# A change to a kernel

A Trainium2 kernel in raw Bass. Each change is traced through the code before it is run; then its result is given, and at the end why.

## The inputs

From the reference program:

~~~python
D_MODEL = 1024
BATCH = 1
SEQ = 128
DEPTH = 1
DEC_BATCH = 1
DEC_SEQ = 256
PAST_LEN = 128
GRID_W = 64
POOL_WIDTH = 512
POOL_GROUPS = 4
POOL_GROUP_DIM = POOL_WIDTH // POOL_GROUPS
POOL_WINDOWS = (2, 4, 8, 16)
MLSTM_HEADS = 4
MLSTM_HEAD_DIM = 128
MLSTM_WIDTH = MLSTM_HEADS * MLSTM_HEAD_DIM
MIX_WIDTH = POOL_WIDTH + MLSTM_WIDTH
N_DIR = 2
GATE_COLS = N_DIR * 2 * MLSTM_HEADS
IN_COLS = POOL_WIDTH + 4 * MLSTM_WIDTH + GATE_COLS
CHUNK = 64
N_EXPERTS = 64
TOP_K = 6
N_EXPERT_GROUPS = 8
TOPK_GROUPS = 4
EXPERT_DIM = 256
SHARED_DIM = 256
ROUTED_SCALE = 2.5
N_MOD = 6
EPS = 1e-6
kernel_name = "hybrid_pool_mlstm_moe_flow_step"
_drawn_inputs = setup_inputs
def setup_inputs(seed: int = 0) -> dict:
    key = jax.random.key(seed)
    ks = jax.random.split(key, 26)
    D = D_MODEL
    H, Dh = MLSTM_HEADS, MLSTM_HEAD_DIM
    def nrm(k, shape, s):
        return jax.random.normal(k, shape, jnp.float32) * s
    def gain(k):
        return 1.0 + nrm(k, (DEPTH, D), 0.05)
    b_i = nrm(ks[0], (DEPTH, N_DIR, 1, H), 0.1)
    b_f = 3.0 + 3.0 * jax.random.uniform(ks[1], (DEPTH, N_DIR, 1, H), jnp.float32)
    return {
        "x_prompt": nrm(ks[2], (BATCH, SEQ, D), 1.0),
        "x_sample": nrm(ks[3], (DEC_BATCH, DEC_SEQ, D), 1.0),
        "state_C": nrm(ks[4], (DEC_BATCH, DEPTH, N_DIR, H, Dh, Dh), 0.3),
        "state_n": nrm(ks[5], (DEC_BATCH, DEPTH, N_DIR, H, Dh), 0.3),
        "state_m": nrm(ks[6], (DEC_BATCH, DEPTH, N_DIR, H), 1.0),
        "c": nrm(ks[7], (DEC_BATCH, D), 1.0),
        "c_ctx": nrm(ks[8], (D,), 1.0),
        "w_ada": nrm(ks[9], (DEPTH, D, N_MOD * D), 0.5 * D ** -0.5),
        "b_ada": nrm(ks[10], (DEPTH, N_MOD * D), 0.1),
        "g_pre_mix": gain(ks[11]),
        "w_in": nrm(ks[12], (DEPTH, D, IN_COLS), D ** -0.5),
        "b_gate": jnp.concatenate([b_i, b_f], axis=2),
        "w_pool": nrm(ks[13], (DEPTH, POOL_GROUPS, POOL_GROUP_DIM, POOL_GROUP_DIM), POOL_GROUP_DIM ** -0.5),
        "pool_scale": 1.0 + nrm(ks[14], (DEPTH, POOL_WIDTH), 0.1),
        "w_out": nrm(ks[15], (DEPTH, MIX_WIDTH, D), MIX_WIDTH ** -0.5),
        "g_post_mix": gain(ks[16]),
        "g_pre_ffn": gain(ks[17]),
        "w_router": nrm(ks[18], (DEPTH, D, N_EXPERTS), D ** -0.5),
        "b_router": nrm(ks[19], (DEPTH, N_EXPERTS), 0.01),
        "w_expert_gu": nrm(ks[20], (DEPTH, N_EXPERTS, D, 2 * EXPERT_DIM), D ** -0.5),
        "w_expert_down": nrm(ks[21], (DEPTH, N_EXPERTS, EXPERT_DIM, D), EXPERT_DIM ** -0.5),
        "w_shared_gu": nrm(ks[22], (DEPTH, D, 2 * SHARED_DIM), D ** -0.5),
        "w_shared_down": nrm(ks[23], (DEPTH, SHARED_DIM, D), SHARED_DIM ** -0.5),
        "g_post_ffn": gain(ks[24]),
    }
def setup_inputs(seed=0):
    import zlib
    import numpy as np
    out = dict(_drawn_inputs(seed))
    spreads = {}
    factors = {'g_post_ffn': 4.048}
    for name, (base, spread) in spreads.items():
        noise = np.random.default_rng([zlib.crc32(name.encode()), seed]).standard_normal(out[name].shape)
        drawn = base * np.exp(spread * noise) if base else spread * noise
        out[name] = __import__('jax').numpy.asarray(drawn.astype(out[name].dtype))
    for name, factor in factors.items():
        out[name] = (out[name] * factor).astype(out[name].dtype)
    return out
~~~

## The kernel

This version passes the check below. Parts that the changes do not touch are left out, as marked.

~~~python
from contextlib import ExitStack
import numpy as np
import concourse.bass as bass
from concourse import mybir
P = 128
D = 1024
NC = D // P
T_CTX, T_LAT = 128, 256
T = T_CTX + T_LAT
NT = T // P
GRID_W = 64
WINDOWS = (2, 4, 8, 16)
# ... lines 13 to 28 left out
SLOTS = 5
PSLOTS = 4
RING = 8
BATCH = 4
FIXED = 6
# ... lines 34 to 42 left out
def blocks_of(rank):
    if rank < FIXED:
        return 2
    return 3 if rank < FIXED + TRIPLES else 1 if rank >= FIRST_SINGLE else 2
def plan():
    three = list(range(FIXED, FIXED + TRIPLES))
    two = list(range(FIXED + TRIPLES, FIRST_SINGLE))
# ... lines 50 to 54 left out
    groups = [[(r, 2) for r in range(f, f + 2)] for f in range(0, FIXED, 2)]
# ... lines 56 to 62 left out
    assert not three and not two and not one and len(groups) == FIXED // 2 + total
    out = []
    for g in groups:
        first, made = 0, []
        for r, n in g:
            assert n == blocks_of(r)
            made.append((r, first, n))
            first += n
        assert first == 4
        out.append(made)
    return out
PLAN = plan()
GROUPS = len(PLAN)
LOADS = [r for g in PLAN for r, _, _ in g]
BATCHES = [[0, 1, 2]] + [list(range(k, min(k + BATCH, GROUPS))) for k in range(3, GROUPS, BATCH)]
NB = len(BATCHES)
BATCH_OF = [(b, j) for b, groups in enumerate(BATCHES) for j in range(len(groups))]
ENDS = [groups[-1] + 1 for groups in BATCHES]
assert FIXED == 2 * len(BATCHES[0]) and SLOTS <= FIXED and sorted(LOADS) == list(range(NE)) and LOADS[:FIXED] == list(range(FIXED))
# ... lines 82 to 97 left out
def shape_constants():
# ... lines 99 to 109 left out
    c[:, C_KEY:C_END] = -np.arange(NE) + LIFT * (np.arange(NE) < FIXED)
# ... lines 111 to 117 left out
def pool_constants():
    c = np.zeros((P, len(WINDOWS), T_CTX + 2 * T_LAT), np.float32)
    for g, w in enumerate(WINDOWS):
# ... lines 121 to 125 left out
    def __init__(self, engine, semaphore, count=0):
        self.engine, self.semaphore, self.count = engine, semaphore, count
# ... lines 128 to 135 left out
def build_layer(nc, t_in, t_out):
    with ExitStack() as ctx:
# ... lines 138 to 150 left out
        def sem(name):
            return ctx.enter_context(nc.semaphore(name))
        w_gu, w_dn, w_lo, tail = [], [], [], []
        for s in range(PSLOTS):
            w_lo.append(at(f"w_lo{s}", [P, NC, 2 * F], cursor[0], F32R))
            w_gu.append(place(f"w_gu{s}", [P, NC, 2 * F]))
# ... lines 157 to 159 left out
        assert NB % 2 == 1
# ... lines 161 to 188 left out
        items = at("items", [P, 8], cursor[0] + 1920)
# ... lines 190 to 197 left out
        w_gu.append(at("w_gu4", [P, NC, 2 * F], Z + 24576))
        w_dn.append(at("w_dn4", [P, 2, D], Z + 40960))
        assert cursor[0] <= nc.sbuf_usable_end, (cursor[0], nc.sbuf_usable_end)
# ... lines 201 to 272 left out
        own_key = at("own_key", [NE, NE], BC + 22784)
        beaten = at("beaten", [NE, NE], BC + 23040)
        ranked = at("ranked", [NE, NE], BC + 23296)
        diag_s = at("diag_s", [NE, NE], BC + 23552)
        sum_sq = small[:, 0:3]
        rstd = small[:, 3:6]
        den = small[:, 6:9]
        rden = small[:, 9:12]
        wsum = small[:, 12:15]
        m0 = small[0:36, 15:16]
        b_gate = small[0:36, 16:18]
        pool_scale = small[:, 18:22]
        ct = small[:, 22:38].rearrange("p (m c) -> p m c", m=2)
        eps = small[:, 38:39]
        sum_sq2 = small[:, 40:43]
        rstd2 = small[:, 43:46]
        psum = ctx.enter_context(nc.psum_tensor("psum", [P, 8 * 512], F32))
        def bank(b, a=0, z=512):
            return psum[:, 512 * b + a:512 * b + z]
        x_in, ct_in, const_in = sem("x_in"), sem("ct_in"), sem("const_in")
        rows_in, gate_in, pool_in = sem("rows_in"), sem("gate_in"), sem("pool_in")
        state_in, router_in, grow2_in = sem("state_in"), sem("router_in"), sem("grow2_in")
        gu_in = [sem(f"gu_in{s}") for s in range(SLOTS)]
        dn_in = [sem(f"dn_in{s}") for s in range(SLOTS)]
        gu_used = [sem(f"gu_used{s}") for s in range(SLOTS)]
        dn_used = [sem(f"dn_used{s}") for s in range(SLOTS)]
        out_sem, m_out = sem("out_sem"), sem("m_out")
        dve_own, act_own = sem("dve_own"), sem("act_own")
        q_in, sel_ready, ada_part, ada_summed = sem("q_in"), sem("sel_ready"), sem("ada_part"), sem("ada_summed")
        zeroed, sc_ready, sq_ready, xn_ready = sem("zeroed"), sem("sc_ready"), sem("sq_ready"), sem("xn_ready")
        mod_ready, modT_done, modT_ready = sem("mod_ready"), sem("modT_done"), sem("modT_ready")
        mod_a_ready, h1_act, h1_dve = sem("mod_a_ready"), sem("h1_act"), sem("h1_dve")
        wgp_ready, gates_done, z_done, z_act, z_dve = (
            sem("wgp_ready"), sem("gates_done"), sem("z_done"), sem("z_act"), sem("z_dve"))
        abs_ready, soft_ready, scans_ready, w_ready, nat_ready = (
            sem("abs_ready"), sem("soft_ready"), sem("scans_ready"), sem("w_ready"), sem("nat_ready"))
        gT_done, gT_ready, em_ready, ktok_done, ktok_ready = (
            sem("gT_done"), sem("gT_ready"), sem("em_ready"), sem("ktok_done"), sem("ktok_ready"))
        w_hi_ready, w_lo_ready, half_used = sem("w_hi_ready"), sem("w_lo_ready"), sem("half_used")
        th_ready, tl_ready, mhi_ready = sem("th_ready"), sem("tl_ready"), sem("mhi_ready")
        dT_done, dT_ready, yp_done, yp_ready = sem("dT_done"), sem("dT_ready"), sem("yp_done"), sem("yp_ready")
        st_done, nm_done, masked, e_ready, p_ready = (
            sem("st_done"), sem("nm_done"), sem("masked"), sem("e_ready"), sem("p_ready"))
        pv_read, state_done = sem("pv_read"), sem("state_done")
        pv_done, nd_ready, unit_ready, kw_ready, c_ready = (
            sem("pv_done"), sem("nd_ready"), sem("unit_ready"), sem("kw_ready"), sem("c_ready"))
        yml_ready, mT_done, mT_ready, mods_out, mods_final = (
            sem("yml_ready"), sem("mT_done"), sem("mT_ready"), sem("mods_out"), sem("mods_final"))
        bc_in = [sem("bc_ctx_in"), sem("bc_lat_in")]
        wo_done, msq, tn_ready, x1_ready, xsq, hp_ready, hi_ready, lo_ready = (
            sem("wo_done"), sem("msq"), sem("tn_ready"), sem("x1_ready"), sem("xsq"), sem("hp_ready"),
            sem("hi_ready"), sem("lo_ready"))
        h2T_done, h2T_ready = sem("h2T_done"), sem("h2T_ready")
        logit_done, prob_ready, emask_ready, pos_done, item_ready, tab_done, tab_ready = (
            sem("logit_done"), sem("prob_ready"), sem("emask_ready"), sem("pos_done"), sem("item_ready"),
            sem("tab_done"), sem("tab_ready"))
        beaten_ready, rank_done, order_item_ready, order_done, order_ready = (
            sem("beaten_ready"), sem("rank_done"), sem("order_item_ready"), sem("order_done"), sem("order_ready"))
        sh_gu_done = sem("sh_gu_done")
        silu_ready, a_ready, aT_done, actT_ready = (
            sem("silu_ready"), sem("a_ready"), sem("aT_done"), sem("actT_ready"))
        f_done, f_added = sem("f_done"), sem("f_added")
        oh_ready, slots_done, wsl_ready = sem("oh_ready"), sem("slots_done"), sem("wsl_ready")
        hgT_done, hgT_ready, ident_ready = sem("hgT_done"), sem("hgT_ready"), sem("ident_ready")
        iota_ready, x_saved, x_back = sem("iota_ready"), sem("x_saved"), sem("x_back")
        ohT_ready, yhi_ready, y_ready = sem("ohT_ready"), sem("yhi_ready"), sem("y_ready")
        grow2_ready, gate_out, gate_rows_in, total_done, fsq, y_out = (
            sem("grow2_ready"), sem("gate_out"), sem("gate_rows_in"), sem("total_done"),
            sem("fsq"), sem("y_out"))
# ... lines 342 to 344 left out
            engine.dma_start(mod_dram[m, first:end, :].rearrange("i (j x) -> j i x", j=4), modrow[m:m + 97:32, first:end, :])\
                .then_inc(semaphore, 16)
        def row_from_dram(engine, dst, m, first, semaphore):
            engine.dma_start(dst, mod_dram[m:m + 1, first:first + 2, :].rearrange("m i x -> m (i x)").broadcast_to([P, D]))\
                .then_inc(semaphore, 16)
        w_ada = t_in["w_ada"][0].rearrange("(p c) n -> p c n", c=NC)
        w_in = t_in["w_in"][0].rearrange("(c p) n -> p c n", p=P)
        w_out = t_in["w_out"][0].rearrange("(c p) n -> p c n", p=P)
        w_sgu = t_in["w_shared_gu"][0].rearrange("(p c) n -> p c n", c=NC)
        w_sdn = t_in["w_shared_down"][0].rearrange("(p j) n -> p j n", j=2)
        w_egu = t_in["w_expert_gu"][0].rearrange("e (p c) n -> e p c n", c=NC)
        w_edn = t_in["w_expert_down"][0].rearrange("e (p j) n -> e p j n", j=2)
        COL = {"u": 0, "q": MW, "k": 2 * MW, "v": 3 * MW, "o": 4 * MW}
        order = ["a0", "a1", "a2", "a3", "q", "a4", "a5", "k", "v", "a6", "a7", "o", "u", "a8", "a9",
                 "w0", "w1", "a10", "a11", "s"]
        chunk = {name: i for i, name in enumerate(order)}
        PRE = len(order) // PSLOTS
        assert len(order) % PSLOTS == 0 and chunk["s"] % PSLOTS == PSLOTS - 1
        def pre(s):
# ... lines 364 to 371 stand in the diff
                return w_ada[:, :, 512 * i:512 * (i + 1)]
            if name[0] == "w":
                i = int(name[1:])
                return w_out[:, :, 512 * i:512 * (i + 1)]
            if name == "s":
                return w_sgu
            return w_in[:, :, COL[name]:COL[name] + MW]
        def dn_base(s):
            return 1 if s == PSLOTS - 1 else 0
        z_units = ([("q", i) for i in range(H)] + [("k", i) for i in range(H)] + [("v", i) for i in range(NT)]
                   + [("o", i) for i in range(NT)] + [("u", i) for i in range(NT)])
        by_act = [n for n, (w, _) in enumerate(z_units) if w in "qko"]
        by_dve = [n for n, (w, _) in enumerate(z_units) if w in "vu"]
        ends = {n: w for n, (w, _) in enumerate(z_units) if n + 1 == len(z_units) or z_units[n + 1][0] != w}
        def wait_chunk(engine, name):
            engine.wait_ge(gu_used[chunk[name] % PSLOTS], chunk[name] // PSLOTS + 1)
        def wait_unit(engine, n):
            if n in ends:
                wait_chunk(engine, ends[n])
# ... lines 391 to 398 left out
        SPLIT = [(w, half) for w in ("q", "k", "v", "o", "u", "w0", "w1") for half in range(2)]
        PARTS = ((0, 2), (2, 4), (4, 8))
        def half_free(engine, k):
            if k >= 2:
                w, half = SPLIT[k - 2]
                if half == 0:
# ... lines 405 to 407 left out
        def low(engine, k):
            w, half = SPLIT[k]
            s = chunk[w] % PSLOTS
            cs = slice(4 * half, 4 * half + 4)
            engine.wait_ge(w_hi_ready, k + 1)
            engine.tensor_tensor(w_lo[s][:, cs, :], w_gu[s][:, cs, :], w_hi[half][:, :, :].bitcast(F32), ALU.subtract)\
# ... lines 414 to 420 left out
        def natural(d, tile):
            if d == 0:
                return slice(P * tile, P * tile + P)
            first = T_CTX - 1 if tile == 0 else T - 1 - P * (tile - 1)
            last = first - P
            return slice(first, last if last >= 0 else None, -1)
        def blocks(d):
            return [(0, 0), (1, 1), (1, 2) if d == 0 else (2, 1), (2, 2)]
        def products(t, n):
            h, d = divmod(n, 2)
            row = H * d + h
            if n >= 1:
                t.wait_ge(c_ready, n)
            for i in range(1, NT):
                ins = t.matmul(bank(7, DV * (i - 1), DV * i), qT[:, h, P * i:P * i + P], c0n[:, row, :],
                               start=True, stop=True)
            t.wait_ge(kw_ready, n + 1)
            t.matmul(bank(7, 2 * DV, 3 * DV), kw[n % 2][:, :], v1[:, 0, h, :], start=True, stop=True).then_inc(state_done, 1)
            t.wait_ge(p_ready, n + 1)
            if n >= 1:
                t.wait_ge(pv_read, 2 * n)
            pt = p_t[n % 2]
            bl = blocks(d)
            for qs in range(NT):
                mine = [b for b in range(4) if bl[b][1] == qs]
                for b in mine:
                    ins = t.matmul(bank(6, DV * qs, DV * (qs + 1)), pt[:, b, :], v1[:, bl[b][0], h, :],
# ... lines 448 to 455 stand in the diff
        assert all(len(groups) == BATCH for groups in BATCHES[1:])
        def chunks_of(k):
            b, j = BATCH_OF[k]
            if b == NB - 1 or (b == 0 and j == 0):
                return []
            return [(b + 1, c) for c in (range(4 * j - 4, 4 * j) if b == 0 else (2 * j, 2 * j + 1))]
        unit = [{(c, j): NC * j + c for c in range(NC) for j in range(3)},
                {(c, j): BATCH * c + j for c in range(NC) for j in range(BATCH)}]
        for b in range(1, NB - 1):
            unit.append({(2 * j + u, g): unit[b][4 * u + g, j] for j in range(BATCH) for u in range(2)
                         for g in range(len(BATCHES[b + 1]))})
        bits = hgT[:, :, :].rearrange("p (a b c d e) q -> p a b c d e q", a=2, b=2, c=2, d=2, e=2)
        def columns_of(b, c):
            first = unit[b][c, 0]
            steps = [unit[b][c, g] - first for g in (1, 2)]
            assert all(unit[b][c, g] == first + sum(d for n, d in enumerate(steps) if g >> n & 1)
                       for g in range(len(BATCHES[b])))
            if len(BATCHES[b]) == 3:
                return hgT[:, :, :].rearrange("p (g c) q -> p c g q", c=NC)[:, c, 0:3, :], False
            at_bit = [slice(None) if 1 << (4 - n) in steps else first >> (4 - n) & 1 for n in range(5)]
# ... lines 476 to 481 left out
        def _(sp):
            for i in range(NT):
                src = t_in["x_prompt"][0] if i == 0 else t_in["x_sample"][0, P * (i - 1):P * i, :]
                sp.dma_start(x[:, i, :], src).then_inc(x_in, 16)
            a7, o = chunk["a7"], chunk["o"]
            for name in order[:a7] + ["o", "a7"] + order[o + 1:]:
                i = chunk[name]
                s = i % PSLOTS
                if i >= PSLOTS:
                    sp.wait_ge(gu_used[s], i // PSLOTS)
                if name == "q":
                    sp.dma_start(w_gu[s][:, 0:NC // 2, :], chunk_source(name)[:, 0:NC // 2, :]).then_inc(q_in, 16)
                    sp.dma_start(w_gu[s][:, NC // 2:NC, :], chunk_source(name)[:, NC // 2:NC, :]).then_inc(gu_in[s], 16)
                    continue
                sp.dma_start(w_gu[s][:, :, :], chunk_source(name)).then_inc(gu_in[s], 16)
                if name == "s":
                    wait_chunk(sp, "w1")
                    sp.dma_start(w_dn[s][:, :, :], w_sdn).then_inc(dn_in[s], 16)
            for e in (0, 1, 2, 4, 3):
                if e < PSLOTS:
                    sp.wait_ge(gu_used[e], PRE)
                else:
                    sp.wait_ge(out_sem, 32)
                    sp.wait_ge(xsq, NT)
# ... lines 506 to 512 stand in the diff
            for k in range(GROUPS):
# ... lines 514 to 524 stand in the diff
                    sp.dma_start(w_dn[late][:, :, :], w_edn[late]).then_inc(dn_in[late], 16)
                for n, e in chosen_e.items():
                    s = n % SLOTS
                    sp.wait_ge(dn_used[s], n // SLOTS + dn_base(s))
                    sp.dma_start(w_dn[s][:, :, :], (w_edn[e:e + 1] if LOADS[n] < FIXED else w_edn[bass.ds(e, 1)]).rearrange("e p j n -> p (e j) n"))\
                        .then_inc(dn_in[s], 16)
            sp.wait_ge(hgT_done, NC * NB)
            sp.wait_ge(slots_done, GROUPS)
            sp.wait_ge(tab_ready, 1)
            sp.dma_start(x[:, :, :], x_dram).then_inc(x_back, 16)
            n_pairs = sp.value_load(table_e[0:1, N_TAB:N_TAB + 1], min_val=0, max_val=OVER_PAIRS)
            def over_pair(jj, q):
# ... lines 537 to 546 stand in the diff
                over_pair(0, 0)
            with sp.Else():
                sp.nop()
            with sp.If(n_pairs > 1):
                over_pair(0, 1)
                with sp.Fori(1, OVER_PAIRS // 2) as jj:
                    for q in range(2):
                        with sp.If(jj * 2 + q < n_pairs):
                            over_pair(jj, q)
                        with sp.Else():
                            sp.nop()
            with sp.Else():
                sp.nop()
            for i in range(NT):
                sp.wait_ge(y_out, i + 1)
                dst = t_out[0][0] if i == 0 else t_out[1][0, P * (i - 1):P * i, :]
                sp.dma_start(dst, x[:, i, :]).then_inc(out_sem, 16)
            sp.wait_ge(out_sem, 16 * (NT + 2))
            sp.wait_ge(m_out, 32)
        @block.scalar
        def _(a):
            own = Chain(a, act_own)
            a.wait_ge(zeroed, 1)
            for m, name in enumerate(("c_ctx", "c")):
                src = (t_in["c_ctx"] if m == 0 else t_in["c"][0]).rearrange("(p c) -> p c", c=NC)
                a.dma_start(ct[:, m, :], src).then_inc(ct_in, 16)
# ... lines 573 to 580 left out
            def high(k):
                w, half = SPLIT[k]
# ... lines 583 to 585 left out
                else:
                    a.wait_ge(gu_in[i % PSLOTS], 16 * (i // PSLOTS + 1))
                half_free(a, k)
                a.activation(w_hi[half][:, :, :], w_gu[i % PSLOTS][:, 4 * half:4 * half + 4, :], ACT.Copy)\
                    .then_inc(w_hi_ready, 1)
            high(0)
            def shifted(c):
                for m, (lo, hi) in enumerate(((0, T_CTX), (T_CTX, T))):
# ... lines 594 to 690 left out
            def exponentials(n):
# ... lines 692 to 700 left out
                for b, (ks, qs) in enumerate(blocks(d)):
                    src = em[d][:, qs, :] if ks == qs else bank(4 + d, P * qs, P * qs + P)
                    ins = a.activation(e_t[n % 2][:, b, :], src, ACT.Exp, bias=gT[:, 0, ks, row:row + 1])
# ... lines 704 to 731 left out
            def h2T_evac(i):
                for half in range(2):
                    a.wait_ge(h2T_done, 2 * i + half + 1)
                    a.activation(hT[:, 4 * half:4 * half + 4, P * i:P * i + P],
                                 bank(2 * i + half).rearrange("p (c t) -> p c t", c=4), ACT.Copy).then_inc(h2T_ready, 1)
# ... lines 737 to 763 left out
            h2T_evac(2)
            a.wait_ge(logit_done, 1)
            a.activation(s_prob[:, :, :], bank(6, 0, NT * NE).rearrange("p (i e) -> p i e", i=NT), ACT.Sigmoid)\
                .then_inc(prob_ready, 1)
            def actT_evac(count, dst):
                a.wait_ge(aT_done, count)
                a.activation(dst[:, :, :], bank(7, 0, F).rearrange("p (j s) -> p j s", j=2), ACT.Copy)\
                    .then_inc(actT_ready, 1)
            for i in range(NT):
                if i:
                    sh_silu(i)
                actT_evac(i + 1, actT_s)
            def hgT_evac(b, c):
                width = P * len(BATCHES[b])
                dst, high_first = columns_of(b, c)
                src = bank(c % 2, 0, width)
                if width == BATCH * P:
                    src = src.rearrange("p (h l q) -> p h l q" if high_first else "p (h l q) -> p l h q", h=2, l=2)
                else:
                    src = src.rearrange("p (g q) -> p g q", q=P)
# ... lines 784 to 794 stand in the diff
            a.wait_ge(gate_out, 32)
            for k in range(GROUPS):
                s_last, loads = load_wait(first_load[k + 1] - 1)
                chunks = chunks_of(k)
                gate(k, s_last, loads)
                for b, c in chunks[:4]:
                    hgT_evac(b, c)
                actT_evac(k + (NT + 1), actT)
                y_high(s_last, loads)
                for b, c in chunks[4:]:
# ... lines 805 to 811 stand in the diff
                        .then_inc(hgT_ready, 1)
                gate(p, 2 * q + 1, loads)
                actT_evac(p + (NT + 1), actT)
                y_high(2 * q + 1, loads)
            a.wait_ge(tab_ready, 1)
            n_pairs = a.value_load(table_e[0:1, N_TAB:N_TAB + 1], min_val=0, max_val=OVER_PAIRS)
            with a.If(n_pairs > 0):
                over(0, 0)
            with a.Else():
                a.nop()
            with a.If(n_pairs > 1):
                over(0, 1)
                with a.Fori(1, OVER_PAIRS // 2) as jj:
                    for q in range(2):
                        with a.If(jj * 2 + q < n_pairs):
                            over(jj, q)
                        with a.Else():
                            a.nop()
            with a.Else():
# ... lines 831 to 839 left out
        def _(v):
# ... lines 841 to 879 left out
            def shifted(c):
                for m, (lo, hi) in enumerate(((0, T_CTX), (T_CTX, T))):
# ... lines 882 to 896 left out
            def ada_sums(i, c_first=0, c_end=NC):
# ... lines 898 to 900 left out
                if c_first == 0:
                    v.wait_ge(gu_in[s], 16 * (n // PSLOTS + 1))
# ... lines 903 to 914 left out
                for c in range(c_first, c_end):
                    for m in range(2):
                        part = bank((4 if i == 4 else 6) + m)
                        out, w, k = part if c < NC - 1 else ada_acc[i][:, m, :], w_gu[s][:, c, :], scT[:, c, m:m + 1]
# ... lines 919 to 925 left out
                        ins.then_inc(*((gu_used[s], 1) if (c, m) == (NC - 1, 1) else (ada_part, 1)))
            v.wait_ge(gate_in, 16 * 5)
            for d in range(2):
                for g in range(2):
                    here = slice(64 * g + 32 * d, 64 * g + 32 * d + H)
                    there = slice(8 * d + 4 * g, 8 * d + 4 * g + H)
# ... lines 932 to 937 left out
            for b, dst in enumerate((g_in, g_lf)):
# ... lines 939 to 963 left out
            for n, rows in enumerate((g_u, g_b, g_t)):
# ... lines 965 to 1143 left out
            def f_first(i):
                for n in range(2):
                    if (i, n) != (NT - 1, 1):
                        v.wait_ge(f_done, 2 * i + n + 1)
                    else:
                        v.wait_ge(dn_used[PSLOTS - 1], 1)
# ... lines 1150 to 1169 left out
            own.link(v.tensor_reduce(items[0:NE, 0:1], own_key[:, :], AX.X, ALU.add))
            v.tensor_scalar(beaten[:, :], key[0:NE, :], items[0:NE, 0:1], None, ALU.is_lt).then_inc(beaten_ready, 1)
            def slots_of(e, weights, rows, column, first, width, after=None):
                own.add(v.tensor_copy(weights[:, :, 2 + 2 * column:4 + 2 * column],
                                      comb2[:, :, bass.ds(e, 1), :].rearrange("p i o w -> p i (o w)")))
                for i in range(NT):
                    dst = rows[:, i, first:first + width]
                    if after is None:
                        ins = v.tensor_scalar(dst, iota[:, 0:width], posm[:, i, bass.ds(e, 1)], None, ALU.is_equal)
                    else:
                        ins = v.tensor_scalar(dst, iota[:, 0:width], after, posm[:, i, bass.ds(e, 1)], ALU.add, ALU.is_equal)
# ... lines 1181 to 1183 left out
            def make_onehot(b, j):
# ... lines 1185 to 1188 left out
                for column, (r, first, n) in enumerate(PLAN[k]):
                    e = r if r < FIXED else v.value_load(table_e[0:1, r:r + 1], min_val=0, max_val=NE - 1)
# ... lines 1191 to 1196 left out
            def make_onehot_over(jj, q):
                for half in range(2):
                    item = jj * 4 + (2 * q + half)
                    e = v.value_load(table_e[0:1, bass.ds(item + NE, 1)], min_val=0, max_val=NE - 1)
                    ins = slots_of(e, token_w[:, 0, 0, :, :], onehot_over, half, CAP * half, CAP, rank0[:, bass.ds(item, 1)])
                    if half == 0:
                        own.add(ins)
                ins.then_inc(oh_ready, 1)
            def tokens_of(made, j, ring, parts):
# ... lines 1206 to 1208 left out
                for column, (first, end) in enumerate(parts):
                    q = slice(first, end)
# ... lines 1211 to 1231 left out
            own.link(v.tensor_reduce(items[0:NE, 1:2], ranked[:, :], AX.X, ALU.add))
            v.tensor_scalar(diag_s[:, :], ident[0:NE, 0:NE], items[0:NE, 1:2], None, ALU.mult).then_inc(order_item_ready, 1)
# ... lines 1234 to 1237 left out
            own.link(v.tensor_scalar(part[:, :], ranks_of, float(FIXED + TRIPLES), float(BLOCK), ALU.is_lt, ALU.mult))
            own.link(v.tensor_tensor(alloc[:, :], alloc[:, :], part[:, :], ALU.add))
            own.link(v.tensor_scalar(part[:, :], ranks_of, float(FIXED), -float(BLOCK), ALU.is_lt, ALU.mult))
# ... lines 1241 to 1247 left out
            def over_items():
# ... lines 1249 to 1258 left out
                own.link(v.tensor_reduce(items[:, 0:1], match2[:, :, :].rearrange("p r e -> p (r e)"), AX.X, ALU.add))
# ... lines 1260 to 1262 left out
                own.link(v.tensor_reduce(items[:, 1:2], match2[:, :, :].rearrange("p r e -> p (r e)"), AX.X, ALU.add))
                own.link(v.tensor_scalar(items[:, 1:2], items[:, 1:2], FAR, None, ALU.add))
                own.add(v.tensor_scalar(diag_e[:, :], ident[:, 0:N_OVER + 2], items[:, 0:1], None, ALU.mult))
                v.tensor_scalar(diag_r[:, :], ident[:, 0:N_OVER + 2], items[:, 1:2], None, ALU.mult).then_inc(item_ready, 1)
# ... lines 1267 to 1288 left out
            def over_count():
                own.link(v.tensor_scalar(match[0:1, 0, 0:OVER_PAIRS], const[0:1, C_IOTA:C_IOTA + OVER_PAIRS], 2.0,
                                         index[0:1, ROUNDS - 1, NE - 1:NE], ALU.mult, ALU.is_lt))
                own.link(v.tensor_reduce(items[0:1, 2:3], match[0:1, 0, 0:OVER_PAIRS], AX.X, ALU.add))
                by_parity = match[0:1, 0, 0:OVER_PAIRS].rearrange("p (n two) -> p two n", two=2)
                own.link(v.tensor_reduce(items[0:1, 3:5], by_parity, AX.X, ALU.add))
                own.link(v.tensor_tensor(items[0:1, 3:4], items[0:1, 3:4], items[0:1, 4:5], ALU.subtract))
                own.link(v.tensor_copy(table_e[0:1, N_TAB + 1:N_TAB + 2], items[0:1, 3:4]))
                v.tensor_copy(table_e[0:1, N_TAB:N_TAB + 1], items[0:1, 2:3]).then_inc(tab_ready, 1)
                v.wait_ge(tab_ready, 1)
            for k in range(GROUPS):
                b, j = BATCH_OF[k]
                nxt = found_after(k - 1) if k else None
                if nxt is not None:
                    for m, g in enumerate(BATCHES[nxt]):
# ... lines 1304 to 1326 left out
            def over(jj, q):
                p = jj * 2 + (GROUPS + q)
                own.count = jj * (2 * STEPS) + (count0 + q * STEPS)
                make_onehot_over(jj, q)
                tokens_of(p + 1, 0, q, HALVES)
                f_add(jj * 2 + (GROUPS + q - 1))
# ... lines 1333 to 1340 left out
            with v.If(n_pairs > 1):
                over(0, 1)
                with v.Fori(1, OVER_PAIRS // 2) as jj:
                    for q in range(2):
                        with v.If(jj * 2 + q < n_pairs):
                            over(jj, q)
# ... lines 1347 to 1366 left out
        def _(g):
            g.wait_ge(zeroed, 2)
            ada_rows = t_in["b_ada"][0].rearrange("(i j x) -> j i x", i=12, j=4)
            for m in range(2):
                g.dma_start(modrow[m:m + 97:32, :, :], ada_rows).then_inc(rows_in, 16)
                for n, name in enumerate(("g_pre_mix", "g_post_mix", "g_pre_ffn")):
                    g.dma_start(grow[m:m + 97:32, n, :, :], t_in[name][0].rearrange("(i j x) -> j i x", i=2, j=4))\
                        .then_inc(rows_in, 16)
            g.wait_ge(gu_in[3], 16)
# ... lines 1376 to 1389 left out
            for m in range(2):
                for k, first in enumerate((4, 8, 6)):
# ... lines 1392 to 1411 left out
        def _(t):
            def ada(i):
# ... lines 1414 to 1417 left out
                t.wait_ge(gu_in[s], 16 * (n // PSLOTS + 1))
# ... lines 1419 to 1422 left out
                for c in range(NC):
                    for j in range(4):
                        ins = t.matmul(bank(b, P * (i % 4), P * (i % 4) + P)[32 * j:32 * j + 32, :],
                                       scT[:, c, :], w_gu[s][:, c, P * j:P * j + P],
                                       start=(c == 0), stop=(c == NC - 1), tile_position=(0, 32 * j))
                ins.then_inc(gu_used[s], 1)
# ... lines 1429 to 1455 left out
            def z_chunk(w):
                units = [n for n, (name, _) in enumerate(z_units) if name == w]
                s = chunk[w] % PSLOTS
                for half in range(2):
                    t.wait_ge(w_lo_ready, SPLIT.index((w, half)) + 1)
                    if w == "q":
                        t.wait_ge(tl_ready, 1 if half == 0 else len(PARTS))
                    for n in units:
                        i = z_units[n][1]
                        prior = before(n)
                        if half == 0 and prior is not None:
# ... lines 1467 to 1470 left out
                        for j in range(4):
                            c = 4 * half + j
                            if n == 0 and c == PARTS[1][0]:
                                t.wait_ge(tl_ready, 2)
                            if w in "qk":
                                cols = slice(DH * i, DH * (i + 1))
                                ins = three(t, bank(z_bank(n), 0, T), (w_hi[half][:, j, cols], w_lo[s][:, c, cols]),
                                            (tT_hi[half][:, j, :], tT_lo[:, c, :]), c == 0, c == NC - 1)
                            else:
                                cols = slice(P * i, P * (i + 1))
                                ins = three(t, bank(z_bank(n)), (tT_hi[half][:, j, cols], tT_lo[:, c, cols]),
                                            (w_hi[half][:, j, :], w_lo[s][:, c, :]), c == 0, c == NC - 1)
                        if half:
                            ins.then_inc(gu_used[s] if n in ends else z_done, 1)
                    if half == 0:
# ... lines 1486 to 1523 left out
            def differences(g):
                if g >= 2:
                    t.wait_ge(dT_ready, g - 1)
                cols = slice(P * g, P * g + P)
# ... lines 1528 to 1555 left out
            def minus_maxima(n):
# ... lines 1557 to 1559 left out
                q = slice(32 * d, 32 * d + H)
# ... lines 1561 to 1575 left out
            def wo_step(n, half, i):
                s = chunk[f"w{n}"] % PSLOTS
                for j in range(4):
                    c = 4 * half + j
                    cols = slice(P * i, P * (i + 1))
                    ins = three(t, bank(2 * i + n), (tT_hi[half][:, j, cols], tT_lo[:, c, cols]),
                                (w_hi[half][:, j, :], w_lo[s][:, c, :]), c == 0, c == NC - 1)
                if half == 0 and i == NT - 1:
                    ins.then_inc(half_used, 1)
                elif half == 1 and i == NT - 1:
                    ins.then_inc(gu_used[s], 1)
                elif half == 1 and n == 1:
# ... lines 1588 to 1608 left out
            for step in range(3 * NT):
                (n, half), i = rest[step // NT], step % NT
                if step < NT:
                    t.wait_ge(mT_ready, i + 1)
                if i == 0:
                    t.wait_ge(w_lo_ready, SPLIT.index((f"w{n}", half)) + 1)
                wo_step(n, half, i)
# ... lines 1616 to 1622 left out
            def sh_gu(i, between=None):
                t.wait_ge(gu_in[s_sh], 16 * PRE)
                for c in range(NC):
                    if c % 4 == 0:
                        t.wait_ge(h2T_ready, 2 * i + c // 4 + 1)
                    if c == 4 and between is not None:
                        tokens_T(between)
                    ins = t.matmul(bank(SH_BANK[i]), hT[:, c, P * i:P * i + P], w_gu[s_sh][:, c, :],
                                   start=(c == 0), stop=(c == NC - 1))
                ins.then_inc(sh_gu_done if i < NT - 1 else gu_used[s_sh], 1)
            def transposes(count, src):
                t.wait_ge(a_ready, count)
                for j in range(2):
                    ins = t.transpose(bank(7, P * j, P * j + P), src[:, j, :], ident)
# ... lines 1637 to 1648 left out
            def sh_down(i):
                t.wait_ge(actT_ready, i + 1)
                t.wait_ge(dn_in[s_sh], 16)
                for n in range(2):
# ... lines 1653 to 1657 left out
                    ins.then_inc(f_done if (i, n) != (NT - 1, 1) else dn_used[s_sh], 1)
# ... lines 1659 to 1704 left out
                ins.then_inc(slots_done, 1)
            def batch_slots(b):
                for j, k in enumerate(BATCHES[b]):
                    slots(onehot[b % 2][:, :, P * j:P * j + P], token_w[:, b % 2, j, :, :], j, len(PLAN[k]))
            def combine(p, c, par):
                i, n = divmod(c, 2)
                t.wait_ge(f_added, p * 6 + (c + 5))
                for part in (y_hi, y_lo):
                    ins = t.matmul(bank(5 + n), onehotT[par][:, i, :], part[:, 512 * n:512 * (n + 1)],
                                   start=(part is y_hi), stop=(part is y_lo))
                ins.then_inc(f_done, 1)
            def tiles_of(group_slots, width):
                made = []
                for s, first, end in group_slots:
                    for col in range(first, end, width):
                        made.append((s, slice(col, col + width), col + width == end))
                return made
            def over_rows():
                t.wait_ge(item_ready, 1)
# ... lines 1724 to 1741 stand in the diff
                            ins = t.matmul(bank(3 + n)[rows, :], actT[:, j, rows], w_dn[s][:, j, 512 * n:512 * (n + 1)],
                                           start=(j == 0), stop=(j == 1), tile_position=(0, rows.start))
                            if n == 1 and j == 1 and last:
                                ins.then_inc(dn_used[s], 1)
            batch_slots(0)
            def combines(k):
                for c in range(6 if k else 0):
                    if c == 0:
                        t.wait_ge(y_ready, k)
                        t.wait_ge(ohT_ready, k)
                    yield combine(k - 1, c, (k + 1) % 2)
            for k in range(GROUPS):
                uses = [load_wait(first_load[k] + m) for m in range(len(PLAN[k]))]
                tiles = tiles_of([(s, BLOCK * f, BLOCK * (f + n)) for (s, _), (_, f, n) in zip(uses, PLAN[k])],
                                 2 * BLOCK if all(n == 2 for _, _, n in PLAN[k]) else BLOCK)
                b, j = BATCH_OF[k]
                t.wait_ge(hgT_ready, NC * (b + 1))
                gate_up(tiles, lambda c: hgT[:, unit[b][c, j], :], uses)
                chunks = chunks_of(k)
# ... lines 1761 to 1767 left out
                else:
                    for m, c in chunks:
                        for some in (range(0, NT), range(NT, 2 * NT)):
                            gather(m, c, some)
                            next(outputs, None)
                    if not chunks:
                        for u in range(4):
                            next(outputs, None)
                if k == 0:
                    sh_down(2)
                transposes(k + (NT + 1), act)
                for u in range(2):
                    next(outputs, None)
                down(k, tiles, uses)
                for m, c in chunks[4:]:
                    gather(m, c)
                if k == OVER_STEP + 1:
                    over_rows()
                if found_after(k) is not None:
# ... lines 1787 to 1793 stand in the diff
                slots(onehot_over, token_w[:, 0, 0, :, :], 0, 2)
                t.wait_ge(hgT_ready, p * 2 + (NC * NB - 2 * GROUPS))
                for c in range(NC):
                    for i in range(NT):
                        for part in (h_hi, h_lo):
                            ins = t.matmul(bank(c // 4, P * (c % 4), P * (c % 4) + P), part[:, i, c, :], onehot_over[:, i, :],
                                           start=(i == 0 and part is h_hi), stop=(i == NT - 1 and part is h_lo))
                    if c % 4 == 3:
                        ins.then_inc(hgT_done, 1)
                t.wait_ge(y_ready, p)
                t.wait_ge(ohT_ready, p)
                for c in range(6):
                    combine(jj * 2 + (GROUPS + q - 1), c, (GROUPS + q - 1) % 2)
                t.wait_ge(hgT_ready, p * 2 + (NC * NB - 2 * GROUPS + 2))
                gate_up(tiles, lambda c: hgT_over[:, c, :], uses)
                transposes(p + (NT + 1), act)
                down(p, tiles, uses)
            def total_so_far(c):
                i, n = divmod(c, 2)
                t.matmul(bank(c), ident, f_acc[:, i, 512 * n:512 * (n + 1)], start=True, stop=False)
# ... lines 1814 to 1837 left out
            with t.Else():
                odd = t.value_load(table_e[0:1, N_TAB + 1:N_TAB + 2], min_val=0, max_val=1)
                over(0, 0)
                with t.If(n_pairs > 1):
                    over(0, 1)
                    with t.Fori(1, OVER_PAIRS // 2) as jj:
                        for q in range(2):
                            with t.If(jj * 2 + q < n_pairs):
                                over(jj, q)
# ... lines 1847 to 1862 left out
def kernel(**inputs):
# ... lines 1864 to 1871 left out
    for key, a in arrays.items():
        t_in[key[3:]] = nc.dram_tensor(key, a.shape, mybir.dt.from_np(a.dtype), kind="ExternalInput").ap()
    t_out = [nc.dram_tensor(f"out_{i}", shape, F32, kind="ExternalOutput").ap() for i, shape in enumerate(_OUTS)]
# ... lines 1875 to 1877 left out
~~~

## The check

Each version is built for the chip and then run in the instruction-level simulator with its race detector on. The run must end, and the outputs must be finite and agree with the reference within bounds. A version can fail by a data race, a semaphore race, a deadlock, NaN or inf, wrong values, a read of memory that it has not written, or a refusal by the build. The simulator fills memory that was never written with NaN and refuses most reads of bytes that still belong to an earlier tile. The race detector takes semaphore waits and drains, with what follows from them, as order. Queue order serves between TensorE's matmuls and transposes, except in the row-tile case below; on another engine it does not order a compute instruction's write after an earlier compute instruction's read, whatever the distance. It also counts as data races, when nothing orders them, two engines on one PSUM bank and 32-partition quadrant, reads included; two matmuls from different row tiles of one tiling mode into one bank and quadrant; and two Pool instructions in which different Q7 cores both read or both write the same 16 partitions, the cores being counted from each operand's start partition. A wait on an engine's compute instruction covers its earlier compute instructions. Most reads of SBUF or PSUM bytes last written under another tensor's name are refused, padding included.

## Change 1, to the kernel above

~~~diff
--- before.py
+++ after.py
@@ -364,8 +364,7 @@
             return PRE if s < PSLOTS else 0
         def loads_of(s):
             return len(range(s, NE, SLOTS))
-        OVER_LOADS = PRE + loads_of(0)
-        assert all(pre(s) + loads_of(s) == OVER_LOADS for s in range(4))
+        assert all(pre(s) == PRE and loads_of(s) == loads_of(0) for s in range(4))
         def chunk_source(name):
             if name[0] == "a" and name != "a":
                 i = int(name[1:])
@@ -448,8 +447,9 @@
                                    start=(b == mine[0]), stop=(b == mine[-1]))
             ins.then_inc(pv_done, 1)
         def load_wait(n):
-            return n % SLOTS, pre(n % SLOTS) + 1 + n // SLOTS
+            return n % SLOTS, 1 + n // SLOTS
         first_load = [sum(len(g) for g in PLAN[:k]) for k in range(GROUPS + 1)]
+        HALF = (slice(0, NC // 2), slice(NC // 2, NC))
         def refills(k):
             return [n + SLOTS for n in range(first_load[k], first_load[k + 1]) if n + SLOTS < NE]
         OVER_STEP = BATCHES[NB - 2][0]
@@ -506,7 +506,8 @@
                     sp.wait_ge(h2T_done, 2 * NT)
                     sp.wait_ge(hi_ready, NT)
                     sp.wait_ge(lo_ready, NT)
-                sp.dma_start(w_gu[e][:, :, :], w_egu[e]).then_inc(gu_in[e], 16)
+                for h in HALF:
+                    sp.dma_start(w_gu[e][:, h, :], w_egu[e, :, h, :]).then_inc(gu_in[e], 16)
                 if not dn_base(e):
                     sp.dma_start(w_dn[e][:, :, :], w_edn[e]).then_inc(dn_in[e], 16)
             sp.wait_ge(order_ready, 1)
@@ -514,11 +515,12 @@
                 chosen_e = {n: LOADS[n] if LOADS[n] < FIXED else
                             sp.value_load(table_e[0:1, LOADS[n]:LOADS[n] + 1], min_val=0, max_val=NE - 1)
                             for n in refills(k)}
-                for n, e in chosen_e.items():
-                    s = n % SLOTS
-                    sp.wait_ge(gu_used[s], pre(s) + n // SLOTS)
-                    sp.dma_start(w_gu[s][:, :, :], (w_egu[e:e + 1] if LOADS[n] < FIXED else w_egu[bass.ds(e, 1)]).rearrange("e p c n -> p (e c) n"))\
-                        .then_inc(gu_in[s], 16)
+                for half, h in enumerate(HALF):
+                    for n, e in chosen_e.items():
+                        s = n % SLOTS
+                        sp.wait_ge(gu_used[s], pre(s) + (2 * (n // SLOTS) - 1 + half))
+                        src = w_egu[e:e + 1, :, h, :] if LOADS[n] < FIXED else w_egu[bass.ds(e, 1), :, h, :]
+                        sp.dma_start(w_gu[s][:, h, :], src.rearrange("e p c n -> p (e c) n")).then_inc(gu_in[s], 16)
                 if k == 0:
                     late = PSLOTS - 1
                     sp.wait_ge(dn_used[late], dn_base(late))
@@ -537,10 +539,11 @@
                 for half in range(2):
                     s = 2 * q + half
                     e = sp.value_load(table_e[0:1, bass.ds(jj * 4 + (NE + s), 1)], min_val=0, max_val=NE - 1)
-                    sp.wait_ge(gu_used[s], jj + OVER_LOADS)
-                    sp.dma_start(w_gu[s][:, :, :], w_egu[bass.ds(e, 1)].rearrange("e p c n -> p (e c) n"))\
-                        .then_inc(gu_in[s], 16)
-                    sp.wait_ge(dn_used[s], jj + (OVER_LOADS - PRE + dn_base(s)))
+                    sp.wait_ge(gu_used[s], jj * 2 + (PRE + 2 * loads_of(s)))
+                    for h in HALF:
+                        sp.dma_start(w_gu[s][:, h, :], w_egu[bass.ds(e, 1), :, h, :].rearrange("e p c n -> p (e c) n"))\
+                            .then_inc(gu_in[s], 16)
+                    sp.wait_ge(dn_used[s], jj + (loads_of(s) + dn_base(s)))
                     sp.dma_start(w_dn[s][:, :, :], w_edn[bass.ds(e, 1)].rearrange("e p j n -> p (e j) n"))\
                         .then_inc(dn_in[s], 16)
             with sp.If(n_pairs > 0):
@@ -784,11 +787,11 @@
                 a.wait_ge(hgT_done, NC * b + c + 1)
                 a.activation(dst, src, ACT.Copy).then_inc(hgT_ready, 1)
             def gate(p, s_last, loads):
-                a.wait_ge(gu_used[s_last], loads)
+                a.wait_ge(gu_used[s_last], loads * 2 + pre(s_last))
                 a.wait_ge(a_ready, p + NT)
                 a.activation(sil[:, :], bank(2, 0, F), ACT.Silu).then_inc(silu_ready, 1)
             def y_high(s_last, loads):
-                a.wait_ge(dn_used[s_last], loads + (dn_base(s_last) - pre(s_last)))
+                a.wait_ge(dn_used[s_last], loads + dn_base(s_last))
                 a.activation(y_hi[:, :], bank(3, 0, 1024), ACT.Copy).then_inc(yhi_ready, 1)
             for c in range(NC):
                 hgT_evac(0, c)
@@ -805,7 +808,7 @@
                     hgT_evac(b, c)
             def over(jj, q):
                 p = jj * 2 + (GROUPS + q)
-                loads = jj + (OVER_LOADS + 1)
+                loads = jj + (loads_of(0) + 1)
                 for n in range(2):
                     a.wait_ge(hgT_done, p * 2 + (NC * NB - 2 * GROUPS + n + 1))
                     a.activation(hgT_over[:, 4 * n:4 * n + 4, :], bank(n).rearrange("p (c s) -> p c s", c=4), ACT.Copy)\
@@ -1724,18 +1727,19 @@
                 t.matmul(bank(7, 256, 256 + N_OVER + 2), ones, diag_e[:, :], start=True, stop=True)
                 t.matmul(bank(7, 384, 384 + N_OVER + 2), ones, diag_r[:, :], start=True, stop=True).then_inc(tab_done, 1)
             def gate_up(tiles, column, uses):
-                for s, loads in uses:
-                    t.wait_ge(gu_in[s], loads * 16)
                 for c in range(NC):
+                    if c % (NC // 2) == 0:
+                        for s, loads in uses:
+                            t.wait_ge(gu_in[s], loads * 32 + 16 * (pre(s) - (c == 0)))
                     for s, rows, last in tiles:
                         ins = t.matmul(bank(2)[rows, :], column(c)[:, rows], w_gu[s][:, c, :],
                                        start=(c == 0), stop=(c == NC - 1), tile_position=(0, rows.start))
-                        if c == NC - 1 and last:
+                        if c in (NC // 2 - 1, NC - 1) and last:
                             ins.then_inc(gu_used[s], 1)
             def down(p, tiles, uses):
                 t.wait_ge(actT_ready, p + (NT + 1))
                 for s, loads in uses:
-                    t.wait_ge(dn_in[s], (loads + (dn_base(s) - pre(s))) * 16)
+                    t.wait_ge(dn_in[s], (loads + dn_base(s)) * 16)
                 for n in range(2):
                     for j in range(2):
                         for s, rows, last in tiles:
@@ -1787,7 +1791,7 @@
                     batch_slots(found_after(k))
             def over(jj, q):
                 p = jj * 2 + (GROUPS + q)
-                loads = jj + (OVER_LOADS + 1)
+                loads = jj + (loads_of(0) + 1)
                 uses = [(2 * q, loads), (2 * q + 1, loads)]
                 tiles = tiles_of([(2 * q, 0, CAP), (2 * q + 1, CAP, P)], CAP)
                 t.wait_ge(oh_ready, p + (NB + 1 - GROUPS))
~~~

### Trace

1. The diff, hunk by hunk.
   - `OVER_LOADS` is replaced by an assertion on `pre(s)` and `loads_of(s)`.
   - `load_wait` now returns the load number without `pre`. `HALF` names chunks 0–3 and 4–7 of `w_gu[s]`.
   - The first expert loads become two DMAs per slot, each adding 16 to `gu_in[e]`.
   - Refills become two passes with separate `gu_used[s]` thresholds.
   - Overflow loads are split likewise, and the `gu_used` and `dn_used` thresholds are rewritten.
   - ScalarE `gate` and `y_high` thresholds change, and so does `loads` in its `over`.
   - TensorE `gate_up` waits on `gu_in` at c=0 and c=4 and increments `gu_used` at c=3 and c=7. `down` and `over` follow the new numbering.

2. Constants. `order` has 20 names, so `PRE = 20 // 4 = 5`. With NE=64 and SLOTS=5, `loads_of` gives 13 for slots 0–3 and 12 for slot 4. The new assertion holds. The one visible use of `OVER_LOADS` beside each changed expression has gone.

3. Value of `gu_in` before the experts. Slot 0 takes chunks 0, 4, 8, 12 and 16. Chunk 4 is "q", whose first half uses `q_in` and whose second half uses `gu_in[0]`. Each of slots 0–3 therefore ends its prelude at 80, and slot 4 at 0. Do the TensorE thresholds match? For `loads=1`, `loads * 32 + 16 * (pre(s) - (c == 0))` gives 32+64=96 at c=0 and 32+80=112 at c=4. The totals are 80+16 and 80+32. Slot 4 gives 16 and 32. The arithmetic agrees.

4. `gu_used`. `if c in (NC // 2 - 1, NC - 1) and last` increments twice per load: slot 0 goes 5→6→7. Refill n=5 has n//5=1, so half 0 waits 5+1=6 and half 1 waits 7. Refill n=9 in slot 4 waits 1 and 2. A middle load n=30 in slot 0 waits 5+11=16 and 17; six earlier loads end at 17 with their last first half at 16. For n=60, n//5=12 gives 28 and 29; twelve loads end at 29. Each destination half has been read before it is overwritten, since matmuls complete in program order. The last tile of that slot carries the increment, so its earlier tiles are covered.

5. Can the two-pass refill deadlock? In group 0 SP issues half 0 of n=5 and n=6, then waits for both second halves used. These depend only on group 0's gate-up, whose loads SP has already issued in full (slots 0 and 1). Later groups likewise need only earlier-issued loads. The late `w_dn[late]` load follows the same group-0 uses. No cycle appears.

6. Overflow. SP waits `jj * 2 + (PRE + 2 * loads_of(s))` = 31 at jj=0, which is 5+26. TensorE has loads=14: c=0 needs 448+64=512, c=4 needs 528. The prior total is 80+13·32=496, then 512 and 528. At jj=1 both sides advance by 32 for `gu_in` and 2 for `gu_used`. ScalarE waits 28+5=33, the value after the second half. The down side: `loads + dn_base(s)` is the old number with `pre` already removed, for both `dn_in` and `dn_used`. These close.

7. Access patterns. `w_egu[e, :, h, :]` is p,c,n with 128 partitions, 4 chunks and 512 columns, matching `w_gu[e][:, h, :]`. In the dynamic form the `e` dimension has size 1, so grouping `(e c)` leaves 4 chunks. All DMAs are plain copies from SP, and no new memory or name arises.

8. What increment does the c=0 wait actually name? The initial lines are `for h in HALF: sp.dma_start(...).then_inc(gu_in[e], 16)`, with nothing between the two issues. On slot 0 the semaphore stands at 80 with DMA A (chunks 0–3) and DMA B (chunks 4–7) both in flight. TensorE waits for 96 and then reads chunk 0. Either A's 16 or B's 16 reaches 96, and so does a mixture. The Trainium skill's DMA page says each DMA finishes independently on up to 16 engines, that completion is not FIFO per issuing queue, and that two DMAs in flight on one semaphore let a threshold pass before the earlier has landed. Being issued from one SP queue therefore closes nothing.

9. Could another wait order A before TensorE's read? The intervening waits on this path, `hgT_ready` and the token chain, do not name the completion of A. In the printed SP code no wait on `gu_in` stands between the two issues. For slots 0–3 the preceding `sp.wait_ge(gu_used[e], PRE)` orders only the older buffer contents. The question stays open for the first group.

10. Does a refill make it worse? On slot 0, TensorE finishes c=3 of load 0 and `gu_used[0]` becomes 6. SP may then issue half 0 of load 5 while DMA B of load 0 is still outstanding, because `gu_used` 6 required only the first-half wait. TensorE then waits for 112 before c=4. The total 112 is reachable by A+B or by A plus the refill's half-0 increment. A wait meant for chunks 4–7 can be met by a later load of chunks 0–3. No printed line orders B ahead of that refill.

11. The older split load of "q" gave its first half a separate `q_in`. Old expert loads had only one DMA outstanding per `gu_in[s]`, since the next issue waited for `gu_used[s]` from a TensorE use that had waited for the former. The new halves lose that separation in initial loads, refills and overflow pairs. The c=4 wait on the full count of a pair would be sound alone, but the c=0 wait is not.

12. Forecast. Counts, destinations and progress agree everywhere traced. The remaining fault is that increments of two unordered DMAs can meet `gu_in[s] >= 96`, present already at group 0 and at later c=0 waits. It implies a possible read of unlanded weights too, but the semaphore ambiguity is the earlier and more direct finding. The expected report is a semaphore race.

Verdict before the run: it fails with a semaphore race (chance of passing: 10 in 100).

### Result

The version failed with a semaphore race.

~~~text
SemaphoreRace: PE (I-8481) waits for semaphore $109 gu_in0 >= 96, which can be met by SP (I-224) (incremented it to 96) and also by SP (I-225) (incremented it to 112): on hardware the wait may pass after either.
~~~

## Trying a fix

Step 8 found it: PE's `gu_in0 >= 96` can be met by SP I-224, chunks 0–3, or I-225, chunks 4–7. A repair must give the halves separate semaphores; initial loads, refills and overflow loads share the slip, so all three and both `gate_up` waits change.

~~~diff
--- before.py
+++ after.py
@@ -294,4 +294,6 @@
         state_in, router_in, grow2_in = sem("state_in"), sem("router_in"), sem("grow2_in")
         gu_in = [sem(f"gu_in{s}") for s in range(SLOTS)]
+        gu_first_in = [sem(f"gu_first_in{s}") for s in range(SLOTS)]
+        gu_half_in = (gu_first_in, gu_in)
         dn_in = [sem(f"dn_in{s}") for s in range(SLOTS)]
         gu_used = [sem(f"gu_used{s}") for s in range(SLOTS)]
@@ -507,6 +509,6 @@
                     sp.wait_ge(hi_ready, NT)
                     sp.wait_ge(lo_ready, NT)
-                for h in HALF:
-                    sp.dma_start(w_gu[e][:, h, :], w_egu[e, :, h, :]).then_inc(gu_in[e], 16)
+                for half, h in enumerate(HALF):
+                    sp.dma_start(w_gu[e][:, h, :], w_egu[e, :, h, :]).then_inc(gu_half_in[half][e], 16)
                 if not dn_base(e):
                     sp.dma_start(w_dn[e][:, :, :], w_edn[e]).then_inc(dn_in[e], 16)
@@ -521,5 +523,5 @@
                         sp.wait_ge(gu_used[s], pre(s) + (2 * (n // SLOTS) - 1 + half))
                         src = w_egu[e:e + 1, :, h, :] if LOADS[n] < FIXED else w_egu[bass.ds(e, 1), :, h, :]
-                        sp.dma_start(w_gu[s][:, h, :], src.rearrange("e p c n -> p (e c) n")).then_inc(gu_in[s], 16)
+                        sp.dma_start(w_gu[s][:, h, :], src.rearrange("e p c n -> p (e c) n")).then_inc(gu_half_in[half][s], 16)
                 if k == 0:
                     late = PSLOTS - 1
@@ -541,7 +543,7 @@
                     e = sp.value_load(table_e[0:1, bass.ds(jj * 4 + (NE + s), 1)], min_val=0, max_val=NE - 1)
                     sp.wait_ge(gu_used[s], jj * 2 + (PRE + 2 * loads_of(s)))
-                    for h in HALF:
+                    for landed, h in zip(gu_half_in, HALF):
                         sp.dma_start(w_gu[s][:, h, :], w_egu[bass.ds(e, 1), :, h, :].rearrange("e p c n -> p (e c) n"))\
-                            .then_inc(gu_in[s], 16)
+                            .then_inc(landed[s], 16)
                     sp.wait_ge(dn_used[s], jj + (loads_of(s) + dn_base(s)))
                     sp.dma_start(w_dn[s][:, :, :], w_edn[bass.ds(e, 1)].rearrange("e p j n -> p (e j) n"))\
@@ -1731,5 +1733,8 @@
                     if c % (NC // 2) == 0:
                         for s, loads in uses:
-                            t.wait_ge(gu_in[s], loads * 32 + 16 * (pre(s) - (c == 0)))
+                            if c == 0:
+                                t.wait_ge(gu_first_in[s], loads * 16)
+                            else:
+                                t.wait_ge(gu_in[s], (loads + pre(s)) * 16)
                     for s, rows, last in tiles:
                         ins = t.matmul(bank(2)[rows, :], column(c)[:, rows], w_gu[s][:, c, :],
~~~

Each semaphore now has at most one expert DMA outstanding: its next increment is issued only after the `gu_used` step behind the wait on the former one. Slot 0's first load gives 16 and 96; overflow at jj=0 gives 224 and 304, matching thirteen earlier loads. The new risks are five more semaphores, with `gu_in0` already at 109, and a left-out wait on the old `gu_in` totals. Both look less likely than a clean run. Chance of passing: 86 in 100.

The patched version passed the check.

The run confirms the separate semaphores; the patched version was not run on a chip. The patch cures the fault and keeps both half loads and the early `gu_used` step; its price is five semaphores. The refill and overflow hunks were not tested alone. "A repair must give the halves separate semaphores" is too strong: waiting for the full pair at c=0 would also remove the ambiguity, but would give up starting on chunks 0–3 before chunks 4–7 have landed.

## Why change 1 failed

The message names the ambiguity, and the Trainium skill's DMA page gives the reason: completion is not FIFO per issuing engine, so when two DMAs in flight share a semaphore, a wait that counts only one of them can be met by the other. A wait for the full count of both does not have this fault, provided no further increment can take the place of one that it counts. Before the change, each expert load was one DMA, and the next on its slot followed a `gu_used` step that TensorE made after waiting for it.

A chip could be harmed too: the page reports stale partitions read under such a shared semaphore. This kernel was not run on one.

The trace in hindsight. The forecast was right. Step 8 decided it.

Step 11 is false in "The c=4 wait on the full count of a pair would be sound alone, but the c=0 wait is not". The c=3 increment raises `gu_used[0]` to 6, which lets SP issue half 0 of load 5 before TensorE has waited for 112. Then 80+16+16 = 112 can come from A and that refill, as step 10 had found.

The result settles step 9's doubt for the first group: no order closes it. The patched version lacks step 10's second ambiguity, because refill half 0 raises `gu_first_in[0]` and the c=4 wait names `gu_in[0]`.

To carry over. When one DMA load is split into parts that are waited for separately, check for each wait that every other increment of its semaphore, by another part or by a refill released by an early `gu_used` step, is either counted by the wait or ordered after the wait or after the increments that it counts.
